# A change to a kernel

A Trainium2 kernel in Tile. Each change is traced through the code before it is run; then its result is given, and at the end why.

## The inputs

From the reference program:

~~~python
D_MODEL = 1024
BATCH = 1
SEQ = 2048
DEPTH = 2
GRID_W = 64
CHUNK = 128
Q_BLOCK = 128
D_A = D_MODEL // 2
H_A = 8
HD_A = D_A // H_A
D_B = D_MODEL // 2
HEAD_DIM = 64
H_B = D_B // HEAD_DIM
KV_HEADS = 2
Q_PER_KV = H_B // KV_HEADS
D_KV = KV_HEADS * HEAD_DIM
ROPE_AXIS_DIM = HEAD_DIM // 2
ROPE_THETA = 10000.0
EPS = 1e-6
SPLITS = (D_A, D_A, D_A, D_B, D_KV, D_KV, D_B)
D_IN = sum(SPLITS)
D_MIX = D_A + D_B
kernel_name = "hybrid_gmlp_axial_gqa_encoder"
_drawn_inputs = setup_inputs
def setup_inputs(seed: int = 0) -> dict:
    key = jax.random.key(seed)
    ks = jax.random.split(key, 12)
    f32 = jnp.float32
    x = jax.random.normal(ks[0], (BATCH, SEQ, D_MODEL), f32)
    w_in = jax.random.normal(ks[1], (DEPTH, D_MODEL, D_IN), f32) * D_MODEL ** -0.5
    w_out = jax.random.normal(ks[2], (DEPTH, D_MIX, D_MODEL), f32) * D_MIX ** -0.5
    pre_g = 1.0 + 0.05 * jax.random.normal(ks[3], (DEPTH, D_MODEL), f32)
    post_g = 1.0 + 0.05 * jax.random.normal(ks[4], (DEPTH, D_MODEL), f32)
    ln_a_g = 1.0 + 0.05 * jax.random.normal(ks[5], (DEPTH, D_A), f32)
    ln_a_b = 0.02 * jax.random.normal(ks[6], (DEPTH, D_A), f32)
    spatial_w = jax.random.normal(ks[7], (DEPTH, H_A, CHUNK, CHUNK), f32) * CHUNK ** -0.5
    spatial_b = 1.0 + 0.05 * jax.random.normal(ks[8], (DEPTH, H_A, CHUNK), f32)
    q_norm_g = 1.0 + 0.05 * jax.random.normal(ks[9], (DEPTH, HEAD_DIM), f32)
    k_norm_g = 1.0 + 0.05 * jax.random.normal(ks[10], (DEPTH, HEAD_DIM), f32)
    return {"x": x, "w_in": w_in, "w_out": w_out, "pre_g": pre_g, "post_g": post_g,
            "ln_a_g": ln_a_g, "ln_a_b": ln_a_b, "spatial_w": spatial_w, "spatial_b": spatial_b,
            "q_norm_g": q_norm_g, "k_norm_g": k_norm_g}
def setup_inputs(seed=0):
    import zlib
    import numpy as np
    out = dict(_drawn_inputs(seed))
    spreads = {}
    factors = {'ln_a_b': 3.579, 'q_norm_g': 8.0, 'k_norm_g': 8.0}
    for name, (base, spread) in spreads.items():
        noise = np.random.default_rng([zlib.crc32(name.encode()), seed]).standard_normal(out[name].shape)
        drawn = base * np.exp(spread * noise) if base else spread * noise
        out[name] = __import__('jax').numpy.asarray(drawn.astype(out[name].dtype))
    for name, factor in factors.items():
        out[name] = (out[name] * factor).astype(out[name].dtype)
    return out
~~~

## The kernel

This version passes the check below. Parts that the changes do not touch are left out, as marked.

~~~python
from contextlib import ExitStack
import concourse.bass as bass
import concourse.tile as tile
from concourse import bass_utils, mybir
from concourse.bass import ds, ts
from concourse.masks import make_identity
from concourse._compat import with_exitstack
F32 = mybir.dt.float32
F32R = mybir.dt.float32r
F16 = mybir.dt.float16
I32 = mybir.dt.int32
AF = mybir.ActivationFunctionType
ALU = mybir.AluOpType
AX = mybir.AxisListType
PSUM = bass.MemoryType.PSUM
DRAM = bass.MemoryType.DRAM
P = 128
D = 1024
ND = D // P
GRP = 512
TPG = GRP // P
NH = 8
HD = 64
NKV = 2
EPS = 1e-6
WB = 256
C_U, C_VA, C_GA, C_Q, C_K, C_GB = 0, 512, 1024, 1536, 2048, 2304
RSQRT_MAGIC = float(0x5F3759DF)
EXP_SHIFT = 4.1588830833596715
EXP_BITS = 0x7F800000
V_TOP = float(268 << 23)
NORM_SCALE = -8192.0 / D ** 0.5
@with_exitstack
def encoder(ctx: ExitStack, tc, x, w_in, w_out, pre_g, post_g, ln_a_g, ln_a_b,
            spatial_w, spatial_b, q_norm_g, k_norm_g, rope, out):
    nc = tc.nc
    S = x.shape[1]
    DEPTH = w_in.shape[0]
    NT = S // P
    NG = S // GRP
    HN = 2
    HALF = min(2, NG)
    const = ctx.enter_context(tc.tile_pool(name="const", bufs=1))
    big = ctx.enter_context(tc.tile_pool(name="big", bufs=6))
    wp = ctx.enter_context(tc.tile_pool(name="wp", bufs=6))
    fp = ctx.enter_context(tc.tile_pool(name="fp", bufs=10))
    rowp = ctx.enter_context(tc.tile_pool(name="rowp", bufs=5))
    lay = ctx.enter_context(tc.tile_pool(name="lay", bufs=1))
    small = ctx.enter_context(tc.tile_pool(name="small", bufs=2))
    psum = ctx.enter_context(tc.tile_pool(name="psum", bufs=1, space=PSUM))
    dram = ctx.enter_context(tc.tile_pool(name="dram", bufs=1, space=DRAM))
    def big_t(shape, name, dt=F32R):
        return big.tile(shape, dt, name=name, tag="big")
    def w_t(shape, name, dt=F32R):
        return wp.tile(shape, dt, name=name, tag="w")
    def f_t(name, n=GRP, dt=F32):
        return fp.tile([P, n], dt, name=name, tag="f")
    def row_t(name, shape=(P, D), dt=F32):
        return rowp.tile(list(shape), dt, name=name, tag="row")
    def ps_t(name):
        return psum.tile([P, GRP], F32, name=name, tag="ps", bufs=7)
    class Pinned:
        def __init__(self, engine):
            self.engine = engine
        def __getattr__(self, name):
            call = getattr(self.engine, name)
            def f(*args, **kw):
                return tc.keep_in_program_order(call(*args, **kw))
            return f
    PE, ACT, DVE, POOL = Pinned(nc.tensor), Pinned(nc.scalar), Pinned(nc.vector), Pinned(nc.gpsimd)
    ident = const.tile([P, P], F32, name="ident")
    make_identity(nc, ident)
    ones1 = const.tile([1, P], F32, name="ones1")
    nc.vector.memset(ones1, 1.0)
    two = const.tile([P, 32], F32, name="two")
# ... lines 76 to 79 left out
    one_h = const.tile([P, 32], F16, name="one_h")
    nc.vector.memset(one_h, 1.0)
    shift = const.tile([P, 1], F32, name="shift")
    nc.vector.memset(shift, EXP_SHIFT)
    ws_d = dram.tile([P, 2, NH * P], F32, name="ws_d")
    xn_d = [[dram.tile([P, D], F32, name=f"xn_{l}_{t}") for t in range(NT)] for l in range(DEPTH - 1)]
    q_d = [dram.tile([NH, 2, HD, GRP], F16, name=f"q_d{g}") for g in range(NG)]
    m_d = [dram.tile([NH, GRP], F16, name=f"m_d{g}") for g in range(NG)]
    gb_d = [dram.tile([P, TPG, NH * HD], F32, name=f"gb_d{g}") for g in range(NG)]
    y_d = [dram.tile([P, ND, 2, GRP], F32, name=f"y_d{g}") for g in range(NG)]
    h_d = [dram.tile([P, D], F32, name=f"h_d{t}") for t in range(HN * TPG)]
    a_d = [dram.tile([P, D], F32, name=f"a_d{j}") for j in range(TPG)]
    z_d = [dram.tile([P, 4, GRP], F32, name=f"z_d{g}") for g in range(NG)]
    def x_src(l, t):
        return x[0, t * P:(t + 1) * P, :] if l == 0 else xn_d[l - 1][t]
    def x_dst(l, t):
        return out[0, t * P:(t + 1) * P, :] if l == DEPTH - 1 else xn_d[l][t]
    def rsqrt_steps(ms, n, tag, v):
        y = small.tile([P, n], F32, name="rs_y", tag=f"rs_y{tag}")
        t = small.tile([P, n], F32, name="rs_t", tag=f"rs_t{tag}")
        steps = [lambda: v.tensor_scalar(y.bitcast(I32), ms.bitcast(I32), -0.5, RSQRT_MAGIC, ALU.mult, ALU.add)]
        for _ in range(3):
            steps += [lambda: v.tensor_tensor(t, y, y, ALU.mult),
                      lambda: v.scalar_tensor_tensor(t, t, -0.5, ms, ALU.mult, ALU.mult),
                      lambda: v.scalar_tensor_tensor(y, t, 1.5, y, ALU.add, ALU.mult)]
        return y, steps
    def rsqrt_row_steps(ss, z, tag, v):
        m = small.tile([P, 1], F32, name="rs_m", tag=f"rs_m{tag}")
        t = small.tile([P, 1], F32, name="rs_t", tag=f"rs_t{tag}")
        steps = [lambda: v.tensor_scalar(m, ss[:, 0:1], ss[:, 1:2], D * EPS, ALU.add, ALU.add),
                 lambda: v.tensor_scalar(z.bitcast(I32), m.bitcast(I32), -0.5, RSQRT_MAGIC, ALU.mult, ALU.add)]
        for c in (-3.0, -12.0, -768.0):
            steps += [lambda: v.tensor_scalar(t, z, z, m, ALU.mult, ALU.mult),
                      lambda c=c: v.tensor_scalar(z, t, c, z, ALU.add, ALU.mult)]
        return steps
    def rsqrt(ms, n, tag):
        y, steps = rsqrt_steps(ms, n, tag, nc.vector)
        for f in steps:
            f()
        return y
    class Obj:
        pass
    class Background:
        def __init__(self):
            self.now = 0
            self.jobs = []
        def add(self, delay, f):
            self.jobs.append((self.now + delay, f))
            self.jobs.sort(key=lambda j: j[0])
        def tick(self):
            self.now += 1
            for _ in range(2):
                if self.jobs and self.jobs[0][0] <= self.now:
                    self.jobs.pop(0)[1]()
        def flush(self):
            while self.jobs:
                self.jobs.pop(0)[1]()
    sums = psum.tile([P, GRP], F32, name="sums")
    bg = Background()
    PASSES = ((0, 0), (0, 1), (1, 0))
    class Project:
        def __init__(self, l):
            self.l = l
            self.stores = []
        def begin(self):
            self.g_pre = lay.tile([P, ND], F32, name="g_pre", bufs=2)
            raw = self.load_w([C_K])
            nc.sync.dma_start(self.g_pre, pre_g[self.l].rearrange("(t p) -> p t", p=P))
            self.w_kv = self.split_w(raw)
        def gains(self):
            l = self.l
            self.two = lay.tile([P, 32], F32, name="two_v")
            self.gain_q = lay.tile([P, 2, HD], F32, name="gain_q")
            self.gain_k = lay.tile([P, 2, HD], F32, name="gain_k")
# ... lines 154 to 159 left out
            top = small.tile([P, 2, 2], F32, name="g_top")
            e = small.tile([P, 2], F32, name="g_exp")
            inv = small.tile([P, 2], F32, name="g_inv")
            for i, gain in enumerate((self.gain_q, self.gain_k)):
                nc.vector.tensor_reduce(top[:, i, 0:1], gain[:, 0], AX.X, ALU.max)
                nc.vector.tensor_reduce(top[:, i, 1:2], gain[:, 0], AX.X, ALU.min, negate=True)
            nc.vector.tensor_tensor(e, top[:, :, 0], top[:, :, 1], ALU.max)
            ei = e.bitcast(I32)
            nc.vector.tensor_scalar(ei, ei, EXP_BITS, None, ALU.bitwise_and)
            nc.vector.tensor_scalar(ei, ei, float(97 << 23), float(157 << 23), ALU.max, ALU.min)
            nc.vector.tensor_scalar(inv.bitcast(I32), ei, -1.0, float(254 << 23), ALU.mult, ALU.add)
            for i, gain in enumerate((self.gain_q, self.gain_k)):
                nc.vector.tensor_scalar(gain, gain, inv[:, i:i + 1], None, ALU.mult)
            self.unit = lay.tile([P, 1], F32, name="unit", bufs=2)
            nc.vector.tensor_scalar(self.unit, e[:, 0:1], e[:, 1:2], HD ** -0.5, ALU.mult, ALU.mult)
        def spatial_weights(self):
            l = self.l
            self.lng = lay.tile([P, 4], F32, name="lng")
            nc.sync.dma_start(self.lng, ln_a_g[l].rearrange("(t p) -> p t", p=P))
            self.zbias = lay.tile([P, 4, P], F32, name="zbias")
            wsT = row_t("wsT")
            for hf in range(2):
                raw = f_t("fa")
                nc.sync.dma_start(raw.rearrange("p (g j) -> p g j", g=4),
                                  spatial_w[l, 4 * hf:4 * hf + 4].rearrange("g i j -> i g j"))
                hi = f_t("fh", dt=F32R)
                lo = f_t("fl", dt=F32R)
                def t(hf=hf, raw=raw, hi=hi, lo=lo):
                    ps = ps_t("pt")
                    for g in range(4):
                        PE.transpose(ps[:, g * P:(g + 1) * P], raw[:, g * P:(g + 1) * P], ident)
                    sl = slice(hf * GRP, (hf + 1) * GRP)
                    nc.vector.tensor_copy(wsT[:, sl], ps)
                    nc.scalar.copy(hi, wsT[:, sl])
                    nc.gpsimd.tensor_tensor(lo, wsT[:, sl], hi.bitcast(F32), ALU.subtract)
                    nc.sync.dma_start(ws_d[:, 0, sl], hi.bitcast(F32))
                    nc.sync.dma_start(ws_d[:, 1, sl], lo.bitcast(F32))
                bg.add(WS_DELAY + 2 * hf, t)
            lnb = f_t("fb")
            nc.sync.dma_start(lnb, ln_a_b[l].partition_broadcast(P))
            sb = row_t("sb_row", (1, D))
            nc.sync.dma_start(sb, spatial_b[l:l + 1].rearrange("o g i -> o (g i)"))
            for c in range(4):
                def b(c=c):
                    ps = ps_t("pt")
                    PE.matmul(ps[:, 0:2 * P], lnb[:, c * P:(c + 1) * P], wsT[:, 2 * c * P:(2 * c + 2) * P],
                              start=True, stop=False)
                    PE.matmul(ps[:, 0:2 * P], ones1, sb[:, 2 * c * P:(2 * c + 2) * P], start=False, stop=True)
                    nc.vector.tensor_copy(self.zbias[0:HD, c, :], ps[0:HD, 0:P])
                    nc.vector.tensor_copy(self.zbias[HD:P, c, :], ps[HD:P, P:2 * P])
                bg.add(WS_DELAY + 8 + 2 * c, b)
        def load_w(self, cols):
            raw = w_t([P, ND, WB], "w_raw", F32)
            n = WB // len(cols)
            for i, c in enumerate(cols):
                nc.sync.dma_start(raw[:, :, i * n:(i + 1) * n],
                                  w_in[self.l, :, c:c + n].rearrange("(d p) e -> p d e", p=P))
            return raw
        def split_w(self, raw):
            hi = w_t([P, ND, WB], "w_hi")
            lo = w_t([P, ND, WB], "w_lo")
            for d in range(ND):
                g = self.g_pre[:, d:d + 1]
                nc.scalar.activation(hi[:, d], raw[:, d], AF.Copy, scale=g)
                nc.vector.scalar_tensor_tensor(lo[:, d], raw[:, d], g, hi.bitcast(F32)[:, d],
                                               ALU.mult, ALU.subtract)
            return hi, lo
        def hT_jobs(self, g, tail=False):
            hT = [big_t([P, 2, ND // 2, GRP], "hT") for _ in range(2)]
            xs = [None] * TPG
            act, dve = (ACT, DVE) if tail else (nc.scalar, nc.vector)
            def prep(j):
                def f():
                    done = self.l > 0 and g < HN
                    src = h_d[g * TPG + j] if done else x_src(self.l, g * TPG + j)
                    if done:
                        xs[j] = xt = [f_t("x_h") for _ in range(2)]
                        for i in range(2):
                            nc.sync.dma_start(xt[i], src[:, i * GRP:(i + 1) * GRP])
                        return
                    row = row_t("x_t")
                    xs[j] = xt = [row[:, 0:GRP], row[:, GRP:D]]
                    nc.sync.dma_start(row, src)
                    junk = ps_t("sq")
                    parts = small.tile([P, 2], F32, name="ss_x", bufs=4)
                    for i in range(2):
                        nc.scalar.activation(junk, xt[i], AF.Square, accum_out=parts[:, i:i + 1])
                    z = small.tile([P, 1], F32, name="rs_x", bufs=4)
                    for f in rsqrt_row_steps(parts, z, "x", nc.vector):
                        f()
                    for i in range(2):
                        nc.vector.tensor_scalar(xt[i], xt[i], z, 1.0 / NORM_SCALE, ALU.mult, ALU.mult)
                return f
            def trans(j, q):
                def f():
                    ps = ps_t("pt").rearrange("p (d t) -> p d t", d=4)
                    for d in range(4):
                        PE.transpose(ps[:, d, :], xs[j][q][:, d * P:(d + 1) * P], ident)
                    sl = slice(j * P, (j + 1) * P)
                    act.copy(hT[q][:, 0, :, sl], ps)
                    dve.tensor_tensor(hT[q][:, 1, :, sl], ps, hT[q].bitcast(F32)[:, 0, :, sl], ALU.subtract)
                return f
            return hT, [prep(j) for j in range(TPG)], [trans(j, q) for j in range(TPG) for q in range(2)]
        def proj_tok(self, hT, j, w, ps=None, c0=0):
            if ps is None:
                ps = ps_t("pp")
            n = 0
            for a, b in PASSES:
                for d in range(ND):
                    PE.matmul(ps[:, c0:c0 + WB], hT[d // 4][:, a, d % 4, j * P:(j + 1) * P], w[b][:, d, :],
                              start=(n == 0), stop=(n == 3 * ND - 1))
                    n += 1
                bg.tick()
            return ps
        def proj_ch(self, hT, w, c0):
            ps = ps_t("pp")
            n = 0
            for a, b in PASSES:
                for d in range(ND):
                    PE.matmul(ps, w[b][:, d, c0:c0 + P], hT[d // 4][:, a, d % 4, :],
                              start=(n == 0), stop=(n == 3 * ND - 1))
                    n += 1
                    if n % 4 == 0:
                        bg.tick()
            return ps
        def rope_rows(self, g, gain):
            cs = f_t("fa").rearrange("p (t a d) -> p t a d", t=TPG, a=2)
            nc.sync.dma_start(cs.rearrange("p t a d -> p t (a d)"),
                              rope[g * GRP:(g + 1) * GRP, :].rearrange("(t p) e -> p t e", p=P))
            nc.gpsimd.tensor_tensor(cs, cs, gain.unsqueeze(1).broadcast_to([P, TPG, 2, HD]), ALU.mult)
            return cs
        def norm_rope(self, banks, n, tb):
            ms = small.tile([P, len(banks), 2, n], F32, name="ms_q", tag=f"ms_q{n}")
# ... lines 293 to 312 left out
        def banked(self, hT, w):
            banks = []
            for i in range(TPG // 2):
                ps = self.proj_tok(hT, 2 * i, w)
                banks.append(self.proj_tok(hT, 2 * i + 1, w, ps, WB))
            return banks
# ... lines 319 to 329 left out
                    def trans(t=g * TPG + 2 * i + j, j=j, kk=kk):
                        pk = ps_t("pt")
                        for k in range(NKV):
                            PE.transpose(pk[:, k * P:(k + 1) * P], kk[:, NKV * j + k], ident)
                        pk = pk[:, 0:NKV * P].rearrange("p (k s) -> p k s", k=NKV)
                        tt = slice(t * P, (t + 1) * P)
                        nc.scalar.copy(k_st[:, :, tt], pk)
                        nc.vector.tensor_tensor(k_lo[0:HD, :, tt], pk[0:HD], k_st[0:HD, :, tt], ALU.subtract)
# ... lines 338 to 357 left out
        def do_va(self, g, vs, ws):
            mv = small.tile([P, TPG, 2], F32, name="mv_v")
            ms = small.tile([P, TPG], F32, name="ms_v")
            for j, v in enumerate(vs):
                st = small.tile([P, 6], F32, name="st_v")
# ... lines 363 to 366 left out
            for j, vh in enumerate(vs):
                nc.vector.tensor_scalar(vh, vh, mv[:, j, 0:1], rs[:, j:j + 1], ALU.subtract, ALU.mult)
                s = Obj()
                def split(s=s, vh=vh):
                    s.hi = f_t("fh", dt=F32R)
                    s.lo = f_t("fl", dt=F32R)
                    nc.scalar.copy(s.hi, vh)
                    nc.gpsimd.tensor_tensor(s.lo, vh, s.hi.bitcast(F32), ALU.subtract)
                def mix(c, s=s, j=j):
                    if c == 0:
                        s.zt = f_t("fb").rearrange("p (c i) -> p c i", c=4)
                    pz = ps_t("pt")
                    cs, gs = slice(c * P, (c + 1) * P), slice(2 * c * P, (2 * c + 2) * P)
# ... lines 380 to 387 left out
                    if c == 3:
                        nc.sync.dma_start(z_d[g][:, :, j * P:(j + 1) * P], s.zt)
                bg.add(1 + 5 * j, split)
                for c in range(4):
                    bg.add(VA_DELAY + 5 * j + c, lambda c=c, mix=mix: mix(c))
        def do_gate(self, g, c, pg, pu):
            z = f_t("fb")
            nc.sync.dma_start(z, z_d[g][:, c, :])
            th = f_t("fa")
            nc.scalar.activation(th, pg, AF.Tanh, scale=0.5)
            nc.vector.scalar_tensor_tensor(th, th, 1.0, pg, ALU.add, ALU.mult)
            nc.vector.tensor_tensor(th, pu, th, ALU.mult)
            nc.vector.scalar_tensor_tensor(th, th, 0.5, z, ALU.mult, ALU.mult)
            hi = f_t("fh", dt=F32R)
            lo = f_t("fl", dt=F32R)
            nc.scalar.copy(hi, th)
            nc.gpsimd.tensor_tensor(lo, th, hi.bitcast(F32), ALU.subtract)
            nc.sync.dma_start(y_d[g][:, c, 0], hi.bitcast(F32))
            nc.sync.dma_start(y_d[g][:, c, 1], lo.bitcast(F32))
        def do_gb(self, g, banks, b):
            for i, ps in enumerate(banks):
                th = f_t("fa")
                nc.scalar.activation(th, ps, AF.Tanh, scale=0.5)
                nc.vector.scalar_tensor_tensor(th, th, 1.0, ps, ALU.add, ALU.mult)
                nc.sync.dma_start(gb_d[g][:, 2 * i:2 * i + 2, b * WB:(b + 1) * WB],
                                  th.rearrange("p (t e) -> p t e", t=2))
        def scale_v(self):
            v32, v16 = self.kv[2:]
            top = small.tile([P, 2], F32, name="v_top")
            row = small.tile([1, 1], F32, name="v_row")
            e = small.tile([P, 1], F32, name="v_exp")
            nc.vector.tensor_reduce(top[:, 0:1], v32.rearrange("p t k d -> p (t k d)"), AX.X, ALU.max)
            nc.vector.tensor_reduce(top[:, 1:2], v32.rearrange("p t k d -> p (t k d)"), AX.X, ALU.min, negate=True)
            nc.vector.tensor_tensor(top[:, 0:1], top[:, 0:1], top[:, 1:2], ALU.max)
            def spread():
                ps = ps_t("pt")
                PE.transpose(ps[0:1, 0:P], top[:, 0:1], ident)
                nc.vector.tensor_reduce(row, ps[0:1, 0:P], AX.X, ALU.max)
            def spread_row():
                self.top = ps_t("pt")
                PE.matmul(self.top[:, 0:1], ones1, row, start=True, stop=True)
            def scale():
                nc.vector.tensor_copy(e, self.top[:, 0:1])
                ei = e.bitcast(I32)
                nc.vector.tensor_scalar(ei, ei, EXP_BITS, None, ALU.bitwise_and)
                nc.vector.tensor_scalar(ei, ei, float(64 << 23), None, ALU.max)
                nc.vector.tensor_scalar(ei, ei, -1.0, V_TOP, ALU.mult, ALU.add)
                nc.vector.tensor_scalar(self.two, two, e, None, ALU.mult)
            def apply(i):
                def f():
                    t = slice(4 * i, 4 * i + 4)
                    hi = v16[:, t, :, 0:HD]
                    nc.scalar.activation(hi, v32[:, t], AF.Copy, scale=e)
                    nc.vector.scalar_tensor_tensor(v16[:, t, :, HD:2 * HD], v32[:, t], e, hi, ALU.mult, ALU.subtract)
                return f
            bg.add(6, spread)
            bg.add(11, spread_row)
            bg.add(13, scale)
            for i in range(NT // 4):
                bg.add(14 + i, apply(i))
        def run(self, kv, first, last_jobs, first_wo):
            self.kv = kv
            hTs = {0: first}
            halves = [list(range(h, min(h + HALF, NG))) for h in range(0, NG, HALF)]
            w_kv = self.w_kv
            for n, gs in enumerate(halves):
                if len(gs) > 1:
                    hTs[gs[1]], preps, trans = self.hT_jobs(gs[1])
                    late = self.l == 0 and n == 0
                    for j, f in enumerate(preps):
                        if late:
                            bg.add(8 + j, f)
                        else:
                            f()
                    for m, f in enumerate(trans):
                        bg.add((13 if late else T_DELAY) + 3 * m // 2, f)
                if n == 0:
                    self.gains()
                w = self.split_w(self.load_w([C_Q]))
                for i, g in enumerate(gs):
                    if i == 0:
                        for f in self.stores:
                            f()
                        self.stores = []
                    if i == len(gs) - 1:
                        raw = self.load_w([C_Q + WB])
                    self.do_kv(g, self.banked(hTs[g], w_kv))
                    if i == len(gs) - 1:
                        w_next = self.split_w(raw)
                        raw = self.load_w([C_VA])
# ... lines 478 to 486 left out
                raw = self.load_w([C_VA + WB])
                ws = [row_t("ws", dt=F32R) for _ in range(2)]
                for i in range(2):
                    nc.sync.dma_start(ws[i].bitcast(F32), ws_d[:, i])
                w = [w, self.split_w(raw)]
                raw = self.load_w([C_GB])
                for g in gs:
                    vs = []
                    for j in range(TPG):
                        ps = self.proj_tok(hTs[g], j, w[0])
                        self.proj_tok(hTs[g], j, w[1], ps, WB)
                        v = f_t("fv")
                        nc.scalar.copy(v, ps)
                        vs.append(v)
                    self.do_va(g, vs, ws)
                w = self.split_w(raw)
                blocks = [[C_GB + WB]] + [[C_GA + c * P, C_U + c * P] for c in range(4)]
                if n + 1 < len(halves):
                    blocks.append([C_K])
                if n + 1 == len(halves):
                    self.scale_v()
                    last_jobs()
# ... lines 509 to 515 left out
                for c in range(4):
                    raw = self.load_w(blocks.pop(0)) if blocks else None
                    for i, g in enumerate(gs):
                        if i == len(gs) - 1 and c == 3 and n + 1 < len(halves):
                            g2 = halves[n + 1][0]
                            hTs[g2], preps, trans = self.hT_jobs(g2)
                            for j in range(TPG):
                                preps[j]()
                            for m, f in enumerate(trans):
                                bg.add(6 + 2 * m, f)
                        pg = self.proj_ch(hTs[g], w, 0)
                        pu = self.proj_ch(hTs[g], w, P)
                        self.do_gate(g, c, pg, pu)
                        if i == 0 and c == 3 and n + 1 == len(halves):
                            hTs[g] = None
                            first_wo()
                        if i == 0 and raw is not None:
                            w_next = self.split_w(raw)
                    w = w_next
                w_kv = w
                bg.flush()
    KK_DELAY = 20
    Q_DELAY = 16
    PRE = 8
    SHARE_0 = 15
    SHARE = 15
    T_DELAY = 9
    VA_DELAY = 9
    LAG = 3
    LAG_LO = 3
    BATCH = 8
    N_HI = 12
    N_F = 4
    N_LO = 12
    LAST_0 = 5
    LAST_1 = 12
    WS_DELAY = 18
    def attend(l, kv, nxt):
        k_st, k_lo, _, v16 = kv
        wo = [[], []]
        g_post = None
        def wout_steps(cs, act, dve):
            for b in range(2):
                wo[b].append(big_t([P, ND // 2, D], "wo"))
            def step(c, hf):
                def f():
                    if hf == 0:
                        step.raw = row_t("wo_raw")
                        nc.sync.dma_start(step.raw, w_out[l, c * P:(c + 1) * P, :])
                    sl = slice(hf * GRP, (hf + 1) * GRP)
                    hi = wo[0][c // 4][:, c % 4, sl]
                    act.copy(hi, step.raw[:, sl])
                    dve.tensor_tensor(wo[1][c // 4][:, c % 4, sl], step.raw[:, sl], hi.bitcast(F32), ALU.subtract)
                return f
            return [step(c, hf) for c in cs for hf in range(2)]
        units = [(qb, h) for qb in range(NG) for h in range(NH)]
        later = {}
        def at(k, f):
            later.setdefault(k, []).append(f)
        state = [Obj() for _ in units]
        pairs = [Obj() for _ in range(len(units) // 2)]
        def load_qm(u):
            qb, h = units[u]
            s = state[u]
            s.qm = f_t("q_m", dt=F16)
            nc.sync.dma_start(s.qm, q_d[qb][h].rearrange("a d t -> (a d) t"))
            s.mx = small.tile([P, TPG, NG], F32, name="mx", bufs=3)
        def load_q(u):
            qb, h = units[u]
            s = state[u]
            s.qs = f_t("q_st", dt=F16)
            nc.sync.dma_start(s.qs, q_d[qb][h].rearrange("a d t -> (a d) t"))
            s.q2 = f_t("q2", dt=F16)
            nc.sync.dma_start(s.q2[0:HD], q_d[qb][h, 0])
            nc.sync.dma_start(s.q2[HD:HD + 1], m_d[qb][h:h + 1])
        def max_step(u, n, pe, dve):
            s = state[u]
            j, c = n // NG, n % NG
            kv = units[u][1] // (NH // NKV)
            ps = ps_t("pmax")
            pe.matmul(ps, s.qm[:, j * P:(j + 1) * P], k_st[:, kv, c * GRP:(c + 1) * GRP], start=True, stop=True)
            dve.tensor_reduce(s.mx[:, j, c:c + 1], ps, AX.X, ALU.max)
        def max_row(u, dve):
            s = state[u]
            s.m = small.tile([P, TPG], F32, name="m_neg", bufs=3)
            dve.tensor_reduce(s.m, s.mx, AX.X, ALU.max, negate=True)
        def stack_max(u, pe, act):
            s = state[u]
            qb, h = units[u]
            ps = ps_t("t2")
            pe.transpose(ps[0:TPG, 0:P], s.m, ident)
            rows = small.tile([TPG, P], F16, name="m_rows")
            act.copy(rows, ps[0:TPG, 0:P])
            nc.sync.dma_start(m_d[qb][h].rearrange("(t p) -> t p", p=P), rows)
        def finish(u, k):
            qb, h = units[u]
            side = h % 2
            s, pr = state[u], pairs[u // 2]
            r, o = slice(side * HD, (side + 1) * HD), slice((1 - side) * HD, (2 - side) * HD)
            def half():
                if side == 0:
                    pr.o = f_t("o_pair")
                ACT.copy(pr.o[r], s.po[o])
            def whole():
                DVE.tensor_tensor(pr.o[r], s.po[r], pr.o[r], ALU.add)
            def den_t():
                s.ds = f_t("den")
                DVE.transpose(s.ds, sums)
            def den():
                s.pd = ps_t("pd")
                rows = s.ds.rearrange("p (t c j) -> p t c j", c=4, j=32)
                for c in range(4):
                    PE.matmul(s.pd[32 * c:32 * c + 32, 0:TPG], layers[l].two, rows[:, :, c, 0], start=True, stop=True)
            def rden():
                s.rd = small.tile([P, TPG], F32, name="rden")
                DVE.reciprocal(s.rd, s.pd[:, 0:TPG])
            def gate():
                gv = pr.gb[:, :, r]
                DVE.tensor_tensor(gv, gv, s.rd.unsqueeze(2).broadcast_to([P, TPG, HD]), ALU.mult)
            def gate_t():
                pr.pg = ps_t("pg")
                for j in range(TPG):
                    PE.transpose(pr.pg[:, j * P:(j + 1) * P], pr.gb[:, j, :], ident)
            def mul():
                DVE.tensor_tensor(pr.o, pr.pg, pr.o, ALU.mult)
            def split():
                y_hi = f_t("y_hi", dt=F32R)
                y_lo = f_t("y_lo", dt=F32R)
                ACT.copy(y_hi, pr.o)
                (DVE if u + 1 == len(units) else POOL).tensor_tensor(y_lo, pr.o, y_hi.bitcast(F32), ALU.subtract)
                if (qb, h) == units[-1]:
                    last_y.extend([y_hi, y_lo])
                    return
                c = 4 + h // 2
                nc.sync.dma_start(y_d[qb][:, c, 0], y_hi.bitcast(F32))
                nc.sync.dma_start(y_d[qb][:, c, 1], y_lo.bitcast(F32))
            if u + 1 == len(units):
                for n, f in ((0, den_t), (0, den), (1, rden), (1, gate), (1, half), (1, whole), (2, gate_t), (2, mul),
                             (2, split)):
                    at(k + n, f)
                return
            at(k, half)
            at(k, whole)
            at(k, den_t)
            narrow.append(den)
            at(k + BATCH, rden)
            at(k + BATCH + 1, gate)
            if side == 0:
                return
            at(k + BATCH + 3, gate_t)
            at(k + BATCH + 4, mul)
            at(k + BATCH + 5, split)
        narrow = []
        post_queue = []
        last_y = []
        def part_steps():
            seq = []
            for j in range(TPG):
                s = Obj()
                def load(s=s, j=j):
                    s.y = w_t([P, ND, 2, P], "y_t")
                    nc.sync.dma_start(s.y.bitcast(F32)[:, 0:4], y_d[NG - 1][:, 0:4, :, j * P:(j + 1) * P])
                    s.o = row_t("o_t")
                def mm(n, c, a, b, hf, s=s):
                    def f():
                        if n == 0:
                            s.ps = ps_t("pout")
                        PE.matmul(s.ps, s.y[:, c, a, :], wo[b][0][:, c, hf * GRP:(hf + 1) * GRP],
                                  start=(n == 0), stop=(n == 11))
                    return f
                def evac(hf, s=s, j=j):
                    def f():
                        ACT.copy(s.o[:, hf * GRP:(hf + 1) * GRP], s.ps)
                        if hf == 1:
                            nc.sync.dma_start(a_d[j], s.o)
                    return f
# ... lines 692 to 695 left out
                seq.append((load, body))
            order = [seq[0][0]] + [lambda: None] * 12
            for j in range(TPG):
                if j + 1 < TPG:
# ... lines 700 to 702 left out
        def product(s, lhs, c, b, hf, start, stop):
            PE.matmul(s.ps[hf], lhs, wo[b][c // 4][:, c % 4, hf * GRP:(hf + 1) * GRP], start=start, stop=stop)
        def out_steps(qb):
            loads, bodies = [], []
            for j in range(TPG):
                t = qb * TPG + j
                s = Obj()
                s.ps = [None, None]
                def load(s=s, j=j):
                    s.y = w_t([P, ND, 2, P], "y_t")
                    for cs in (slice(0, 4), slice(4, ND)):
                        nc.sync.dma_start(s.y.bitcast(F32)[:, cs], y_d[qb][:, cs, :, j * P:(j + 1) * P])
                def begin(s=s, t=t):
                    s.x = row_t("x_r")
                    nc.sync.dma_start(s.x, x_src(l, t))
                    s.o = row_t("o_t")
                    s.ss = small.tile([P, 2], F32, name="ss_o", bufs=4)
                def mm(n, c, a, b, s, hf):
                    def f():
                        if n == 0:
                            s.ps[hf] = ps_t("pout")
                        product(s, s.y[:, c, a, :], c, b, hf, n == 0, n == 3 * ND - 1)
                    return f
                def evac(s, hf, t):
                    def f():
                        sl = slice(hf * GRP, (hf + 1) * GRP)
                        ACT.activation(s.o[:, sl], s.ps[hf], AF.Square, accum_out=s.ss[:, hf:hf + 1])
                        DVE.tensor_tensor(s.o[:, sl], s.ps[hf], g_post[:, sl], ALU.mult)
                        if hf == 1:
                            post_queue.extend(post_steps(s, t))
                    return f
                body = [begin]
                for hf in range(2):
                    mms = [(c, a, b) for c in range(ND) for a, b in PASSES]
                    body += [mm(n, *m, s, hf) for n, m in enumerate(mms)] + [evac(s, hf, t)]
                loads.append(load)
                bodies.append(body)
            seq = [loads[0], loads[1]]
            for j, body in enumerate(bodies):
                seq += body
                if j + 2 < TPG:
                    seq.append(loads[j + 2])
            return seq
        def last_steps():
            qb = NG - 1
            held = TPG // 2
            tiles = [Obj() for _ in range(TPG)]
            def load_y(i):
                def f():
                    y = w_t([P, ND, 2, P], "y_t").rearrange("p c a t -> p (c a t)")[:, 0:3 * 4 * P]
                    y = y.rearrange("p (c a t) -> p c a t", c=3, a=2)
                    nc.sync.dma_start(y.bitcast(F32), y_d[qb][:, 4:ND - 1, :, i * 2 * P:(i + 1) * 2 * P])
                    for k in range(2):
                        s = tiles[2 * i + k]
                        s.y = y[:, :, :, k * P:(k + 1) * P]
                        s.ps = [None, None]
                return f
            def load_part(i):
                def f():
                    while post_queue:
                        post_queue.pop(0)()
                    for j in (2 * i, 2 * i + 1):
                        tiles[j].o = row_t("o_t")
                        nc.sync.dma_start(tiles[j].o, a_d[j])
                        tiles[j].ss = small.tile([P, 2], F32, name="ss_o", bufs=4)
                return f
            def load_x(i):
                def f():
                    x = w_t([P, 2, D], "x_w", F32)
                    for k in range(2):
                        tiles[2 * i + k].x = x[:, k]
                        nc.sync.dma_start(x[:, k], x_src(l, qb * TPG + 2 * i + k))
                return f
            def mm(s, hf, n, c, a, b, stop):
                def f():
                    if n == 0:
                        s.ps[hf] = ps_t("pout")
                    product(s, s.y[:, c - 4, a, :], c, b, hf, n == 0, stop)
                return f
            def rest(s, j, hf):
                def f():
                    if j >= held:
                        s.ps[hf] = ps_t("pout")
                    for n, (a, b) in enumerate(PASSES):
                        product(s, last_y[a][:, j * P:(j + 1) * P], ND - 1, b, hf, n == 0 and j >= held, n == 2)
                return f
            def add(s, hf):
                def f():
                    o = s.o[:, hf * GRP:(hf + 1) * GRP]
                    DVE.tensor_tensor(o, s.ps[hf], o, ALU.add)
                return f
            def square(s, hf):
                def f():
                    ACT.activation(s.ps[hf], s.o[:, hf * GRP:(hf + 1) * GRP], AF.Square,
                                   accum_out=s.ss[:, hf:hf + 1])
                return f
            def post(i):
                def f():
                    both = [post_steps(tiles[j], qb * TPG + j, last=True) for j in (2 * i, 2 * i + 1)]
                    for pair in zip(*both):
                        post_queue.extend(pair)
                return f
            seq = []
            for j, s in enumerate(tiles):
                for hf in range(2):
                    mms = [(c, a, b) for c in range(4, ND - 1) for a, b in PASSES]
                    seq += [mm(s, hf, n, *m, j >= held and n == 8) for n, m in enumerate(mms)]
                    if j >= held:
                        seq.append(add(s, hf))
# ... lines 812 to 821 left out
        def post_steps(s, t, last=False):
            z = small.tile([P, 1], F32, name="rs_o", bufs=4)
            def gain(i):
                sl = slice(i * WB, (i + 1) * WB)
                return lambda: POOL.tensor_tensor(s.o[:, sl], s.o[:, sl], g_post[:, sl], ALU.mult)
            def add(hf):
                def f():
                    sl = slice(hf * GRP, (hf + 1) * GRP)
                    DVE.scalar_tensor_tensor(s.o[:, sl], s.o[:, sl], z, s.x[:, sl], ALU.mult, ALU.add)
                    if last and nxt is None:
                        nc.sync.dma_start(x_dst(l, t)[:, sl], s.o[:, sl])
                return f
            steps = ([gain(i) for i in range(D // WB)] if last else []) + rsqrt_row_steps(s.ss, z, "o", DVE) + [add(0), add(1)]
            def store():
                nc.sync.dma_start(x_dst(l, t), s.o)
# ... lines 837 to 840 left out
            if nxt is not None and t < HN * TPG:
                ss = small.tile([P, 2], F32, name="ss_o", bufs=4)
                zh = small.tile([P, 1], F32, name="rs_o", bufs=4)
                def square(hf):
                    sl = slice(hf * GRP, (hf + 1) * GRP)
                    return lambda: ACT.activation(s.x[:, sl], s.o[:, sl], AF.Square, accum_out=ss[:, hf:hf + 1])
                def scale(hf):
                    sl = slice(hf * GRP, (hf + 1) * GRP)
                    return lambda: DVE.tensor_scalar(s.x[:, sl], s.o[:, sl], zh, 1.0 / NORM_SCALE,
                                                     ALU.mult, ALU.mult)
                steps += [square(0), square(1)] + rsqrt_row_steps(ss, zh, "o", DVE) + [scale(0), scale(1)]
                steps.append(lambda: nc.sync.dma_start(h_d[t], s.x))
            return steps
        total = len(units) * NT
        fill = []
        fill_to = NH * NT
        pre = min(PRE, len(units) - 2)
        steps = TPG * NG
        span = ((len(units) - 1) * NT - 16) // (len(units) - pre)
        def before():
            n0 = 0
            for u in range(pre):
                bg.add(max(n0 - 10, 0), lambda u=u: load_qm(u))
                for n in range(steps):
                    bg.add(n0 + 4 + n, lambda u=u, n=n: max_step(u, n, PE, nc.vector))
                bg.add(n0 + steps + 6, lambda u=u: max_row(u, nc.vector))
                bg.add(n0 + steps + 8, lambda u=u: stack_max(u, PE, nc.scalar))
                n0 += steps
            bg.add(n0 + 4, lambda: load_q(0))
            bg.add(n0 + 4, lambda: load_qm(pre))
        def first_wo():
            nonlocal g_post
            g_post = row_t("g_post")
            nc.sync.dma_start(g_post, post_g[l].partition_broadcast(P))
            nc.scalar.mul(g_post, g_post, 1.0 / NORM_SCALE)
            for f in wout_steps(range(4), nc.scalar, nc.vector):
                f()
        yield before, first_wo
        both = [w_t([P, 8, GRP], "p_parts", F16) for _ in range(3)]
        both = [b[:, n] for b in both for n in range(8)]
        his, los = both[:N_HI], both[N_HI:]
        fs = w_t([P, N_F, GRP], "p_f", F32)
        def p_hi(k):
            return his[k % N_HI]
        def p_f(k):
            return fs[:, k % N_F]
        def p_lo(k):
            return los[k % N_LO]
        for n, f in enumerate(wout_steps(range(4, ND), ACT, DVE)):
            at(12 + 12 * n, f)
        at(1, lambda: fill.extend(part_steps()))
        for u in range(1, len(units)):
            at(u * NT - 10, lambda u=u: load_q(u))
        for u in range(pre, len(units)):
            k0 = (u - pre) * span
            if k0 >= 8:
                at(k0 - 8, lambda u=u: load_qm(u))
            for n in range(steps):
                at(k0 + n * span // steps, lambda u=u, n=n: max_step(u, n, PE, DVE))
            at(k0 + span + 1, lambda u=u: max_row(u, DVE))
            at(k0 + span + 3, lambda u=u: stack_max(u, PE, ACT))
        def load_gb(u):
            qb, h = units[u]
            pairs[u // 2].gb = f_t("gb").rearrange("p (t e) -> p t e", t=TPG)
            nc.sync.dma_start(pairs[u // 2].gb, gb_d[qb][:, :, (h // 2) * P:(h // 2 + 1) * P])
        def pop_fill(n):
            for _ in range(n):
                if fill and fill[0] is None:
                    if not last_y:
                        return
                    fill.pop(0)
                if fill:
                    fill.pop(0)()
        def weight(k):
            return 2 if k >= total - 2 * NT else 1
        end = total + LAG_LO
        def sub_lo(k, engine):
            engine.tensor_tensor(p_lo(k), p_f(k), p_hi(k), ALU.subtract)
        def dve_share(k):
            n = SHARE_0 if k < NH * NT else SHARE
            return k * n // 100 != (k + 1) * n // 100
        def begin_last():
            nonlocal fill_to
            assert not fill
            fill.extend(last)
            fill_to = end + LAST_1
        load, last = last_steps()
        if nxt is not None:
            at(end + 3, nxt.begin)
        at(total - LAST_0 - 7, load)
        at(total - LAST_0, begin_last)
        for k in range(end + 4):
            if k < total:
                u, i = k // NT, k % NT
                s = state[u]
                kv = units[u][1] // (NH // NKV)
                if i == 0 and units[u][1] % 2 == 0:
                    load_gb(u)
                ss = slice(i * P, (i + 1) * P)
                sp = ps_t("sp")
                PE.matmul(sp, k_st[:, kv, ss], s.qs, start=True, stop=False)
                PE.matmul(sp, k_lo[0:HD + 1, kv, ss], s.q2[0:HD + 1], start=False, stop=True)
                ACT.activation(p_hi(k), sp, AF.Exp, bias=shift, scale=layers[l].unit)
                ACT.activation(p_f(k), sp, AF.Exp, bias=shift, scale=layers[l].unit)
                if not dve_share(k):
                    sub_lo(k, POOL)
            for _ in range(2):
                if post_queue:
                    post_queue.pop(0)()
            kb = k - 1
            if 0 <= kb < total and dve_share(kb):
                sub_lo(kb, DVE)
            for f in later.pop(k, []):
                f()
            if k >= end:
                pop_fill((4, 5, 20)[min(k - end, 2)])
            elif fill:
                room = sum(weight(q) for q in range(k, max(k + 1, fill_to)))
                pop_fill(-(-len(fill) * weight(k) // room))
            kb = k - LAG
            if 0 <= kb < total:
                u, i = kb // NT, kb % NT
                s = state[u]
                kv = units[u][1] // (NH // NKV)
                if i == 0:
                    s.po = ps_t("po")
                PE.matmul(s.po, v16[:, i, kv, :], p_hi(kb), start=(i == 0), stop=False)
            kb = k - LAG_LO
            if 0 <= kb < total:
                u, i = kb // NT, kb % NT
                s = state[u]
                kv = units[u][1] // (NH // NKV)
                if i % BATCH == BATCH - 1:
                    while narrow:
                        narrow.pop(0)()
                    for n in range(i - BATCH + 1, i + 1):
                        kn = kb - i + n
                        q = n % 2 * HD
                        for c in range(0, HD, 32):
                            PE.matmul(s.po[q + c:q + c + 32], v16[:, n, kv, c:c + 32], p_lo(kn),
                                      start=False, stop=(n >= NT - 2))
                        q = HD - q
                        PE.matmul(sums[q:q + 32], one_h, p_lo(kn), start=(n < 2), stop=(n >= NT - 2))
                        PE.matmul(sums[q + 32:q + HD], one_h, p_hi(kn), start=(n < 2), stop=(n >= NT - 2))
                if i == NT - 1:
                    finish(u, k + 1)
                    if units[u][1] == NH - 1 and u + 1 < len(units):
                        fill_to = min(k + 16 + NH * NT, total - LAST_0)
                        at(k + 16, lambda qb=units[u][0]: fill.extend(out_steps(qb)))
        assert not later
        if nxt is not None:
            nxt.first, preps, trans = nxt.hT_jobs(0, True)
            for j in range(TPG):
                bg.add(1 + j, preps[j])
                bg.add(6 + 4 * j, trans[2 * j])
                bg.add(8 + 4 * j, trans[2 * j + 1])
        n = 0
        while fill:
            pop_fill(1)
            n += 1
            if n % 2 == 0:
                bg.tick()
            for _ in range(2):
                if post_queue:
                    post_queue.pop(0)()
        bg.flush()
        while post_queue:
            post_queue.pop(0)()
    layers = [Project(l) for l in range(DEPTH)]
    layers[0].first, preps, trans = layers[0].hT_jobs(0)
    for j in range(TPG):
        preps[j]()
        if j == 0:
# ... lines 1014 to 1019 left out
    for l in range(DEPTH):
        k_t = big_t([P, 2, NKV, S], "k_t", F16)
        kv = [k_t[:, 0], k_t[:, 1]]
        v_t = big_t([P, 2, NT * NKV * HD], "v_st")
        kv.append(v_t.bitcast(F32)[:, 0].rearrange("p (t k d) -> p t k d", t=NT, k=NKV))
        kv.append(v_t.bitcast(F16)[:, 1].rearrange("p (t k d) -> p t k d", t=NT, k=NKV))
        nc.vector.memset(kv[1][HD:HD + 1], 1.0)
        att = attend(l, kv, layers[l + 1] if l + 1 < DEPTH else None)
        layers[l].run(kv, layers[l].first, *next(att))
        for _ in att:
            pass
_INS = ['x', 'w_in', 'w_out', 'pre_g', 'post_g', 'ln_a_g', 'ln_a_b', 'spatial_w', 'spatial_b',
        'q_norm_g', 'k_norm_g']
def _rope_table(seq):
    import numpy as np
    pos = np.arange(seq)
    inv = (np.float32(10000.0) ** (-np.arange(0, 32, 2, dtype=np.float32) / np.float32(32))).astype(np.float32)
    parts = []
    for p in (pos // 64, pos % 64):
        ang = p.astype(np.float32)[:, None] * inv[None, :]
        parts.append((np.cos(ang), np.sin(ang)))
    c = np.concatenate([parts[0][0], parts[0][0], parts[1][0], parts[1][0]], axis=1)
    s = np.concatenate([-parts[0][1], parts[0][1], -parts[1][1], parts[1][1]], axis=1)
    return np.ascontiguousarray(np.concatenate([c, s], axis=1).astype(np.float32))
def kernel(**inputs):
# ... lines 1045 to 1054 left out
    for name, a in given:
        arrays[f"in_{name}_dram"] = a
        args.append(nc.dram_tensor(f"in_{name}_dram", a.shape, _mybir.dt.from_np(a.dtype), kind="ExternalInput").ap())
    args.append(nc.dram_tensor("out_0_dram", shape, _mybir.dt.float32, kind="ExternalOutput").ap())
# ... lines 1059 to 1063 left out
~~~

## The check

Each version is built for the chip and then run in the instruction-level simulator with its race detector on. The run must end, and the outputs must be finite and agree with the reference within bounds. A version can fail by a data race, a semaphore race, a deadlock, NaN or inf, wrong values, a read of memory that it has not written, or a refusal by the build. The simulator fills memory that was never written with NaN and refuses most reads of bytes that still belong to an earlier tile. Tile gives a tile its slot at its first write; tiles of one tag take their slots in the order in which the code first writes them, while other ready work may be reordered; a deadlock over slots is found when the kernel is built.

## Change 1, to the kernel above

~~~diff
--- before.py
+++ after.py
@@ -42,7 +42,7 @@
     HALF = min(2, NG)
     const = ctx.enter_context(tc.tile_pool(name="const", bufs=1))
     big = ctx.enter_context(tc.tile_pool(name="big", bufs=6))
-    wp = ctx.enter_context(tc.tile_pool(name="wp", bufs=6))
+    wp = ctx.enter_context(tc.tile_pool(name="wp", bufs=8))
     fp = ctx.enter_context(tc.tile_pool(name="fp", bufs=10))
     rowp = ctx.enter_context(tc.tile_pool(name="rowp", bufs=5))
     lay = ctx.enter_context(tc.tile_pool(name="lay", bufs=1))
@@ -543,10 +543,10 @@
     VA_DELAY = 9
     LAG = 3
     LAG_LO = 3
-    BATCH = 8
-    N_HI = 12
+    BATCH, BATCH_END = 16, 8
+    N_HI = 20
     N_F = 4
-    N_LO = 12
+    N_LO = 20
     LAST_0 = 5
     LAST_1 = 12
     WS_DELAY = 18
@@ -658,13 +658,16 @@
             at(k, whole)
             at(k, den_t)
             narrow.append(den)
-            at(k + BATCH, rden)
-            at(k + BATCH + 1, gate)
+            n = batch(u + 1)
+            at(k + n, rden)
+            at(k + n + 1, gate)
             if side == 0:
                 return
-            at(k + BATCH + 3, gate_t)
-            at(k + BATCH + 4, mul)
-            at(k + BATCH + 5, split)
+            at(k + n + 3, gate_t)
+            at(k + n + 4, mul)
+            at(k + n + 5, split)
+        def batch(u):
+            return BATCH_END if u >= len(units) - 3 else BATCH
         narrow = []
         post_queue = []
         last_y = []
@@ -876,7 +879,7 @@
             for f in wout_steps(range(4), nc.scalar, nc.vector):
                 f()
         yield before, first_wo
-        both = [w_t([P, 8, GRP], "p_parts", F16) for _ in range(3)]
+        both = [w_t([P, 8, GRP], "p_parts", F16) for _ in range((N_HI + N_LO) // 8)]
         both = [b[:, n] for b in both for n in range(8)]
         his, los = both[:N_HI], both[N_HI:]
         fs = w_t([P, N_F, GRP], "p_f", F32)
@@ -970,10 +973,11 @@
                 u, i = kb // NT, kb % NT
                 s = state[u]
                 kv = units[u][1] // (NH // NKV)
-                if i % BATCH == BATCH - 1:
+                size = batch(u)
+                if i % size == size - 1:
                     while narrow:
                         narrow.pop(0)()
-                    for n in range(i - BATCH + 1, i + 1):
+                    for n in range(i - size + 1, i + 1):
                         kn = kb - i + n
                         q = n % 2 * HD
                         for c in range(0, HD, 32):
@@ -985,8 +989,8 @@
                 if i == NT - 1:
                     finish(u, k + 1)
                     if units[u][1] == NH - 1 and u + 1 < len(units):
-                        fill_to = min(k + 16 + NH * NT, total - LAST_0)
-                        at(k + 16, lambda qb=units[u][0]: fill.extend(out_steps(qb)))
+                        fill_to = min(k + BATCH + 8 + NH * NT, total - LAST_0)
+                        at(k + BATCH + 8, lambda qb=units[u][0]: fill.extend(out_steps(qb)))
         assert not later
         if nxt is not None:
             nxt.first, preps, trans = nxt.hT_jobs(0, True)
~~~

### Trace

1. Diff, in order.
   - `wp` bufs 6 to 8: tag `w`, 8 KiB a slot.
   - `BATCH` 16 with `BATCH_END` 8; `N_HI` and `N_LO` 12 to 20: rings of F16 [P, 512] slices.
   - `finish`: `rden`, `gate`, `gate_t`, `mul`, `split` are placed by `n = batch(u + 1)`; this moves the lives of tag `f` tiles (`den`, `gb`, `o_pair`, `y_hi`, `y_lo`).
   - `batch(u)`: 8 for the last three units, else 16.
   - `both`: (20+20)//8 = 5 tiles instead of 3.
   - The low-part loop uses `size`: `s.po` and `sums`.
   - `out_steps` starts at k + 24 instead of k + 16.

2. SBUF space. `big` is 6 × 16384 = 98304, `w` is 8 × 8192 = 65536, `f` is 10 × 2048 = 20480, `row` is 5 × 4096 = 20480; together 204800. The Trainium skill's SBUF page gives 224 KiB less 16 KiB of scratch, about 208 KiB, so about 8,000 remain. Printed `lay` tiles, rounded to 32 bytes: `zbias` 2048, the gains 1024, `two` 128, `g_pre` 64, `unit` 64, `lng` 32, so 3360. `const`: 512 + 512 + 128 + 64 + 32 = 1248. That leaves about 3,400 for `small`. Its printed tags come to about 2.7 KB (`m_rows` 512, `mx` 192, the rest mostly 64 to 128 each). Lines 76 to 79 and norm_rope are left out, so the total cannot be closed exactly; the printed part fits.

3. `w` slots. Held through attention: 5 `p_parts` and 1 `p_f`, 6 of 8, leaving 2 for `y_t`. Before it was 4 of 6, also leaving 2. `out_steps` loads two tiles and a third only after body 0. This stays in balance.

4. Ring depth. At iteration k with kb = k-3 and i = 15, the batch reads kn = k-18 … k-3, while parts up to k have been written: 19 entries in 20 slots. Writing k+1 reuses the slot of k-19, which belonged to the preceding batch and was read at k-16. The halves `his = both[:20]`, `los = both[20:]` have 20 entries each. Size 8 needs 11. No overwrite before use in program order.

5. Accumulation. `s.po` starts at i = 0 on all partitions and the low parts follow with `start=False`. In `sums`, n = 0 starts quadrants 2 and 3, n = 1 starts 0 and 1, and n = 14, 15 stop. With size 16 the first batch holds all n; with size 8 the second has n = 8 … 15. `den_t` at K+1 reads `sums` before the next unit's start. This closes.

6. Is `den` issued before `rden`? With the last batch of unit u at iteration K, `finish(u, K+1)` appends `den` to `narrow`; it is popped at the next unit's first batch, K + batch(u+1). `rden` is at K + 1 + batch(u+1), one later. For u = 28 the next size is 8 and agrees. The last unit returns earlier. The order is right.

7. Tag `f`, 10 slots: do the longer lives fit? Take a pair starting at B = 32p, NT = 16, 32 units.
   - `gb`: B to `gate_t` at 16(2p+1)+19+19 = B+54.
   - `o_pair`: from `half` at B+19 to `split` at B+56.
   - `den` of the even unit: B+19 to B+34; of the odd unit: B+35 to B+50.
   - `q_st` and `q2` of unit u: 16u-10 to 16u+15.
   - `q_m`: span = (31·16-16)//24 = 20, so from 20m-8 to 20m+18.
   - `y_hi`, `y_lo`: from `split`.
   
   With the old BATCH, `split` came at B+48, phase 16 of the next pair: 1 `gb`, 1 `o_pair`, no `den`, 2 q tiles, up to 2 `q_m`, plus 2 y tiles: 8.

8. Now `split` is at phase 24 of the next pair. Live there: 1 `gb`, 2 `o_pair` (the old one until `split`, the new one since phase 19), 1 `den`, 4 q tiles (`load_q` for the following unit ran at phase 22), and 1 or 2 `q_m`. That is 9 or 10 before `y_hi` and `y_lo` ask for two more. Over-demand alone is only a wait, so the question is whether a slot can come free without the waiting instruction.

9. One `q_m`, such as k = 88: `y_hi` gets slot 10 and `y_lo` on POOL waits. Later `sub_lo` calls wait behind it, and ACT stops when `p_f` (4 slots) is full, about k+5. PE may still reach the scores at phase 31 if PSUM slots allow, freeing q tiles. No certain stop here. At k = 56 two `q_m` are live, but the older one ends at 58, which PE can reach.

10. k = 152 (B = 128, phase 24; `split` of units 6 and 7). `load_qm(16)` has m = 8 and runs at 160-8 = 152; it was registered in `later` before the loop, so it comes ahead of `split`. `q_m` of unit 15 started at 132 and its last `max_step` is at 140 + 15·20//16 = 158. Live: `gb` 1, `o_pair` 2, `den` 1, q of units 9 and 10 makes 4, `q_m` 2: all 10.
    `ACT.copy(y_hi, pr.o)` needs an eleventh. What may free one:
    - the old `o_pair`: only after this copy and `y_lo`;
    - the new `o_pair` and `gb`: around 182 to 184;
    - `den`: at the batch at 162;
    - q of unit 9: scores at k = 159;
    - older `q_m`: PE matmul at 158.

11. Can PE reach 158 while ACT stands? ACT is `Pinned`, so `p_hi(153)` comes after the copy. PE is `Pinned` too: at k = 156 it issues `PE.matmul(s.po, ..., p_hi(kb))` with kb = 153, which needs that exp. Every later PE instruction, including the matmuls at 158 and 159, is behind it. So the copy waits for a slot, the slot for PE, and PE for ACT behind the copy. A cycle. The given first-write order forbids letting `y_hi` pass `load_q(10)` or `load_qm(16)`.

12. Remaining: the `out_steps` start moves by 8, past `split` at 16u+40 (K+22), so the last y store precedes the loads at K+24. Left-out lines of part_steps, last_steps and post_steps could only add to tag `f` demand.

13. Weighing: the ring, the order of `den` and `rden`, and accumulation are sound. Space is close but the printed sum fits, so a refusal is only possible. The slot cycle at k = 152 follows from the printed lines with ten `f` slots. The forecast is a deadlock over slots of tag `f`, found while building.

Verdict before the run: it deadlocks (chance of passing: 10 in 100).

### Result

The version deadlocked.

~~~text
DeadlockException: Deadlock detected!
Tile y_t_10010 (needed by I-10011, InstDMACopy from kernel.py::717) is waiting for a slot of tag 'w' of pool 'wp' (bufs=8); all of that tag's slots are held by p_f_7042, p_parts_7037, p_parts_7038, p_parts_7039, p_parts_7040, p_parts_7041, y_t_9522, y_t_9525.
Tile y_hi_9499 (needed by I-9501, InstTensorCopy from kernel.py::68) is waiting for a slot of tag 'f' of pool 'fp' (bufs=10); all of that tag's slots are held by den_9434, gb_9079, o_pair_8926, o_pair_9431, q2_9226, q2_9464, q_m_9203, q_m_9496, q_st_9224, q_st_9462.
Tile pmax_9551 (needed by I-9552, InstMatmult from kernel.py::68) is waiting for a slot of tag 'ps' of pool 'psum' (bufs=7); all of that tag's slots are held by pmax_9535, po_9436, pout_9542, sp_9506, sp_9515, sp_9529, sp_9545.
If the tiles on a line above must be live at the same time, raise bufs= for their tag or give some of them another tag.
  line 1063, in kernel: with _tile.TileContext(nc) as tc:
~~~

## Trying a fix

Steps 10 and 11 found this: `y_hi_9499` waits while all ten `f` slots are held, by two `o_pair`, four q tiles and two `q_m` among others. The repair must load q after `split` at phase 24; eleven `f` slots likely exceed SBUF.

~~~diff
--- before.py
+++ after.py
@@ -894,5 +894,5 @@
         at(1, lambda: fill.extend(part_steps()))
         for u in range(1, len(units)):
-            at(u * NT - 10, lambda u=u: load_q(u))
+            at(u * NT - 6, lambda u=u: load_q(u))
         for u in range(pre, len(units)):
             k0 = (u - pre) * span
~~~

At phase 24, one `gb`, two `o_pair`, one `den`, two q tiles and two `q_m` make eight; the two y tiles fill ten. The q loads at phase 26 can wait for the y stores, which need nothing behind them. Phases 10 to 15 also reach ten with two `gb`, one `o_pair` and four q tiles. The margin is nil, and PSUM, `wp` or the unprinted `small` total may still hide a second fault, but the printed counts close. Chance of passing: 82 in 100.

The patched version passed the check.

The passing run confirms that `load_q` at `u * NT - 6` breaks the slot cycle; it was not run on a chip. The patch cures the fault for the check, keeps the batches of 16, and gives up four iterations of load lead. "must load q after `split`" is too strong: `q_st` and `q2` are 1024 bytes each and could share a slot. "likely exceed SBUF" follows from the printed tiles and the count of step 2: an eleventh slot would leave about 1,400 bytes for `small`, whose printed tiles take more than 2000. No run tested it.

## Why change 1 failed

The deciding rule comes from the code and the rules stated under the check: `keep_in_program_order` holds each engine's order, and a tile must get a slot at its first write. A wait for a slot is harmless only if the instructions that free one do not stand behind the waiting write.

Before the change, `split` ran at phase 16, ahead of the new `o_pair` at 19 and the q loads at 22, so ten slots were enough.

On a chip. The build stops while the instructions are being ordered, so no program exists and nothing reaches a chip.

The trace in hindsight. Steps 10 and 11 decided it, and the holders that step 10 counts agree with the message. PE stops somewhat earlier than at the `s.po` matmul named in step 11: the message shows it waiting for a PSUM slot for a `pmax` tile, but the cycle is the same. The space doubt of step 2, which rested on left-out lines, is settled by the patched version, which leaves every pool as the change set it. That version also keeps the ring depths and the batch order of steps 4 to 6. Step 12's remark about part_steps, last_steps and post_steps was a guess that the result did not need.

To carry over. When a delay grows in a software pipeline with pinned engines, recount the live tiles of each shared tag at the moved first write, for every phase of loops with different periods, and check whether any slot can come free without the engine that waits.
